# A change to a kernel

A Trainium2 kernel in Tile for eight cores. Each change is traced through the code before it is run; then its result is given, and at the end why.

## The reference

~~~python
import math
import jax, jax.numpy as jnp
from jax import lax
import numpy as np
D_MODEL = 1024
BATCH = 1
SEQ = 1024
DEPTH = 1
SSM_GROUP = 16
SSM_WIDTH = D_MODEL // 2
SSM_GROUPS = SSM_WIDTH // SSM_GROUP
SSM_STATE = 64
CONV_WIDTH = D_MODEL
CONV_K = 3
D_FF = 4 * D_MODEL
NORM_EPS = 1e-6
DT_MIN = 1e-3
DT_MAX = 1e-1
SPLIT_SIZES = (SSM_WIDTH, CONV_WIDTH, CONV_WIDTH, CONV_WIDTH, D_MODEL, D_MODEL)
IN_COLS = sum(SPLIT_SIZES)
SPLIT_POINTS = tuple(int(v) for v in np.cumsum(SPLIT_SIZES)[:-1])
kernel_name = "hybrid_s5_shortconv_gated_block"
def rmsnorm(x, g):
    xf = x.astype(jnp.float32)
    var = jnp.mean(xf * xf, axis=-1, keepdims=True)
    return (xf * lax.rsqrt(var + NORM_EPS) * g.astype(jnp.float32)).astype(x.dtype)
def _ssm_combine(e1, e2):
    a1r, a1i, b1r, b1i = e1
    a2r, a2i, b2r, b2i = e2
    ar = a1r * a2r - a1i * a2i
    ai = a1r * a2i + a1i * a2r
    br = a2r * b1r - a2i * b1i + b2r
    bi = a2r * b1i + a2i * b1r + b2i
    return (ar, ai, br, bi)
def s5_branch(u, lam_re, lam_im, log_dt, b_re, b_im, c_re, c_im, d_skip):
    f32 = jnp.float32
    bsz, seq, _ = u.shape
    uf = u.astype(f32).reshape(bsz, seq, SSM_GROUPS, SSM_GROUP)
    lr = lam_re.astype(f32)
    li = lam_im.astype(f32)
    dt = jnp.exp(log_dt.astype(f32))[:, None]
    mag = jnp.exp(lr * dt)
    ab_re = mag * jnp.cos(li * dt)
    ab_im = mag * jnp.sin(li * dt)
    er = ab_re - 1.0
    ei = ab_im
    den = lr * lr + li * li
    q_re = (er * lr + ei * li) / den
    q_im = (ei * lr - er * li) / den
    br = b_re.astype(f32)
    bi = b_im.astype(f32)
    bb_re = q_re[..., None] * br - q_im[..., None] * bi
    bb_im = q_re[..., None] * bi + q_im[..., None] * br
    bu_re = jnp.einsum('gnc,bsgc->bsgn', bb_re, uf)
    bu_im = jnp.einsum('gnc,bsgc->bsgn', bb_im, uf)
    a_re = jnp.broadcast_to(ab_re[None, None], (1, seq, SSM_GROUPS, SSM_STATE))
    a_im = jnp.broadcast_to(ab_im[None, None], (1, seq, SSM_GROUPS, SSM_STATE))
    _, _, s_re, s_im = lax.associative_scan(_ssm_combine, (a_re, a_im, bu_re, bu_im), axis=1)
    y = (jnp.einsum('gcn,bsgn->bsgc', c_re.astype(f32), s_re)
         - jnp.einsum('gcn,bsgn->bsgc', c_im.astype(f32), s_im))
    y = y + d_skip.astype(f32).reshape(SSM_GROUPS, SSM_GROUP) * uf
    return y.reshape(bsz, seq, SSM_WIDTH)
def causal_short_conv(v, w, b):
    seq = v.shape[1]
    vp = jnp.pad(v, ((0, 0), (CONV_K - 1, 0), (0, 0)))
    out = b
    for k in range(CONV_K):
        out = out + w[k] * vp[:, k:k + seq]
    return out
def mixer_block(xn, w_in, b_in, lam_re, lam_im, log_dt, b_re, b_im, c_re, c_im, d_skip,
                w_glu_a, w_glu_b, conv_w, conv_b, w_conv_out, w_out):
    proj = jnp.einsum('bsd,de->bse', xn, w_in) + b_in
    u_ssm, c_bgate, c_cgate, c_val, g_ssm, g_conv = jnp.split(proj, SPLIT_POINTS, axis=-1)
    y_ssm = s5_branch(u_ssm, lam_re, lam_im, log_dt, b_re, b_im, c_re, c_im, d_skip).astype(xn.dtype)
    z = jax.nn.gelu(y_ssm)
    y_a = jnp.einsum('bse,ed->bsd', z, w_glu_a) * jax.nn.sigmoid(jnp.einsum('bse,ed->bsd', z, w_glu_b))
    y_b = jnp.einsum('bse,ed->bsd', c_bgate * causal_short_conv(c_cgate * c_val, conv_w, conv_b), w_conv_out)
    merged = jax.nn.sigmoid(g_ssm) * y_a + jax.nn.sigmoid(g_conv) * y_b
    return jnp.einsum('bsd,de->bse', merged, w_out)
def squared_relu_mlp(xn, w_ff1, w_ff2):
    h = jax.nn.relu(jnp.einsum('bsd,df->bsf', xn, w_ff1))
    return jnp.einsum('bsf,fd->bsd', h * h, w_ff2)
def setup_float32(seed: int = 0) -> dict:
    key = jax.random.key(0)
    ks = jax.random.split(key, 24)
    L, D, G, N, C = DEPTH, D_MODEL, SSM_GROUPS, SSM_STATE, SSM_GROUP
    nrm = jax.random.normal
    x = nrm(ks[0], (BATCH, SEQ, D), jnp.float32)
    norm_mix_g = 1.0 + 0.02 * nrm(ks[1], (L, D), jnp.float32)
    w_in = nrm(ks[2], (L, D, IN_COLS), jnp.float32) * D ** -0.5
    b_in = 0.02 * nrm(ks[3], (L, IN_COLS), jnp.float32)
    n_idx = jnp.arange(N, dtype=jnp.float32)
    lam_re = -0.5 + 0.01 * nrm(ks[4], (L, G, N), jnp.float32)
    lam_im = math.pi * n_idx[None, None, :] + 0.01 * nrm(ks[5], (L, G, N), jnp.float32)
    log_dt = jax.random.uniform(ks[6], (L, G), jnp.float32, math.log(DT_MIN), math.log(DT_MAX))
    ssm_b_re = nrm(ks[7], (L, G, N, C), jnp.float32) * (2.0 * C) ** -0.5
    ssm_b_im = nrm(ks[8], (L, G, N, C), jnp.float32) * (2.0 * C) ** -0.5
    ssm_c_re = nrm(ks[9], (L, G, C, N), jnp.float32) * (2.0 * N) ** -0.5
    ssm_c_im = nrm(ks[10], (L, G, C, N), jnp.float32) * (2.0 * N) ** -0.5
    ssm_d = 1.0 + 0.1 * nrm(ks[11], (L, SSM_WIDTH), jnp.float32)
    w_glu_a = nrm(ks[12], (L, SSM_WIDTH, D), jnp.float32) * SSM_WIDTH ** -0.5
    w_glu_b = nrm(ks[13], (L, SSM_WIDTH, D), jnp.float32) * SSM_WIDTH ** -0.5
    conv_w = nrm(ks[14], (L, CONV_K, CONV_WIDTH), jnp.float32) * CONV_K ** -0.5
    conv_b = 0.02 * nrm(ks[15], (L, CONV_WIDTH), jnp.float32)
    w_conv_out = nrm(ks[16], (L, CONV_WIDTH, D), jnp.float32) * CONV_WIDTH ** -0.5
    w_out = nrm(ks[17], (L, D, D), jnp.float32) * D ** -0.5
    norm_mlp_g = 1.0 + 0.02 * nrm(ks[18], (L, D), jnp.float32)
    w_ff1 = nrm(ks[19], (L, D, D_FF), jnp.float32) * D ** -0.5
    w_ff2 = nrm(ks[20], (L, D_FF, D), jnp.float32) * D_FF ** -0.5
    norm_final_g = 1.0 + 0.02 * nrm(ks[21], (D,), jnp.float32)
    return {"x": x, "norm_mix_g": norm_mix_g, "w_in": w_in, "b_in": b_in,
            "lam_re": lam_re, "lam_im": lam_im, "log_dt": log_dt,
            "ssm_b_re": ssm_b_re, "ssm_b_im": ssm_b_im, "ssm_c_re": ssm_c_re, "ssm_c_im": ssm_c_im,
            "ssm_d": ssm_d, "w_glu_a": w_glu_a, "w_glu_b": w_glu_b,
            "conv_w": conv_w, "conv_b": conv_b, "w_conv_out": w_conv_out, "w_out": w_out,
            "norm_mlp_g": norm_mlp_g, "w_ff1": w_ff1, "w_ff2": w_ff2, "norm_final_g": norm_final_g}
def reference_float32(x, norm_mix_g, w_in, b_in, lam_re, lam_im, log_dt, ssm_b_re, ssm_b_im, ssm_c_re, ssm_c_im,
              ssm_d, w_glu_a, w_glu_b, conv_w, conv_b, w_conv_out, w_out, norm_mlp_g, w_ff1, w_ff2,
              norm_final_g):
    h = x
    for l in range(DEPTH):
        xn = rmsnorm(h, norm_mix_g[l])
        h = h + mixer_block(xn, w_in[l], b_in[l], lam_re[l], lam_im[l], log_dt[l],
                            ssm_b_re[l], ssm_b_im[l], ssm_c_re[l], ssm_c_im[l], ssm_d[l],
                            w_glu_a[l], w_glu_b[l], conv_w[l], conv_b[l], w_conv_out[l], w_out[l])
        xn = rmsnorm(h, norm_mlp_g[l])
        h = h + squared_relu_mlp(xn, w_ff1[l], w_ff2[l])
    return rmsnorm(h, norm_final_g)
_drawn_inputs = setup_float32
def setup_float32(seed=0):
    import zlib
    import numpy as np
    out = dict(_drawn_inputs(seed))
    spreads = {}
    factors = {'norm_mix_g': 2.848,
     'b_in': 3.038,
     'lam_re': 64.0,
     'lam_im': 36.264,
     'log_dt': 37.088,
     'ssm_b_re': 51.328,
     'ssm_b_im': 50.624,
     'ssm_c_re': 50.64,
     'ssm_c_im': 50.968,
     'conv_b': 21.055,
     'norm_mlp_g': 12.02,
     'norm_final_g': 7.613,
     'ssm_d': 8.0}
    for name, (base, spread) in spreads.items():
        noise = np.random.default_rng([zlib.crc32(name.encode()), seed]).standard_normal(out[name].shape)
        drawn = base * np.exp(spread * noise) if base else spread * noise
        out[name] = __import__('jax').numpy.asarray(drawn.astype(out[name].dtype))
    for name, factor in factors.items():
        out[name] = (out[name] * factor).astype(out[name].dtype)
    return out
def setup_inputs():
    return {k: jnp.asarray(v).astype(jnp.bfloat16) for k, v in setup_float32(0).items()}
def reference(**inputs):
    out = reference_float32(**{k: v.astype(jnp.float32) for k, v in inputs.items()})
    return jax.tree.map(lambda v: v.astype(jnp.bfloat16), out)
~~~

## The kernel

This version passes the check below. Parts that the changes do not touch are left out, as marked.

~~~python
import contextlib
import concourse.bass as bass
import concourse.tile as tile
from concourse import mybir
from concourse.libnrt import (
    PhysicalAddress,
    get_dma_mask_from_physical,
    logical_to_physical_core_id,
)
from concourse.masks import make_identity
BF = mybir.dt.bfloat16
F32 = mybir.dt.float32
AF = mybir.ActivationFunctionType
OP = mybir.AluOpType
POOL = mybir.EngineType.Pool
ORDERED = {mybir.EngineType.SP, mybir.EngineType.PE, mybir.EngineType.Activation, mybir.EngineType.DVE, POOL}
EPS = 1e-6
MAGIC = 12582912.0
TWO_PI = 6.283185307179586
KEEP = {
    "x_own", "cols", "g_fin", "w_ga", "w_gb", "w_co", "w_o", "w_f1", "x_tl", "pairs", "z_mine", "z_all",
    "c_mine", "c_all", "g_mine", "g_all", "xg", "ident", "sqrt_eps", "colt",
}
def input_shard_spec():
    every = ("core_a", "core_b", "hbm")
    return {
        "lam_re": (None, every, None),
        "lam_im": (None, every, None),
        "log_dt": (None, every),
        "ssm_b_re": (None, every, None, None),
        "ssm_b_im": (None, every, None, None),
        "ssm_c_re": (None, every, None, None),
        "ssm_c_im": (None, every, None, None),
        "ssm_d": (None, every),
        "conv_w": (None, None, every),
        "conv_b": (None, every),
        "w_ff1": (None, None, "hbm"),
        "w_ff2": (None, "hbm", None),
    }
def _peer(arm, rank):
    lg = arm.logical - arm.logical % 8 + rank
    phys = logical_to_physical_core_id(lg, arm.node_id_4, trn_type="TRN2")
    pa = PhysicalAddress.from_phys(phys)
    return pa, get_dma_mask_from_physical(arm.pa.phys, phys)
def kernel(tc: tile.TileContext, ins: dict, outs: list) -> None:
    nc = tc.nc
    out = outs[0]
    v, s, g, te, sy = nc.vector, nc.scalar, nc.gpsimd, nc.tensor, nc.sync
    pid = sy.partition_id()
    pid_g = g.partition_id()
    with (
        tc.tile_pool(name="sb", bufs=1) as sb,
        tc.tile_pool(name="ps", bufs=1, space=bass.MemoryType.PSUM) as pp,
        contextlib.ExitStack() as early_stack,
    ):
        early = early_stack.enter_context(tc.tile_pool(name="early", bufs=1))
        def T(name, shape, dt=BF):
            return (sb if name in KEEP else early).tile(shape, dt, name=name)
        def PS(tag, shape, dt, bufs):
            return pp.tile(shape, dt, name=tag, tag=tag, bufs=bufs)
# ... lines 61 to 63 left out
        w_in = T("w_in", [128, 8, 704])
        rows = T("rows", [16, 128])
        rowt = T("rowt", [22, 128])
        ldt = T("ldt", [128, 4])
        cnat = T("cnat", [64, 2, 2, 64])
        ynat = T("ynat", [128, 2, 4, 16])
# ... lines 70 to 75 left out
        w_o = T("w_o", [128, 8, 1024])
        w_f1 = T("w_f1", [128, 8, 2048])
        z_mine = T("z_mine", [128, 4, 128])
        z_all = T("z_all", [128, 4, 128])
        c_mine = T("c_mine", [128, 8, 128])
        c_all = T("c_all", [128, 8, 128])
        g_mine = T("g_mine", [128, 2, 8, 128])
        g_all = T("g_all", [128, 8, 2, 128])
        cols = T("cols", [128, 16], F32)
        colt = T("colt", [128, 22], F32)
        g_mix = lambda k: cols[:, k : k + 1]
        lam_re, lam_im = cols[:, 8:12], cols[:, 12:16]
        tcol = lambda i: colt[:, i : i + 1]
        xT_own = [T("xT_own%d" % i, [128, 2, 128]) for i in range(4)]
        xT = [T("xT%d" % i, [128, 8, 2, 128]) for i in range(4)]
        xg = T("xg", [128, 8, 128])
        diag = T("diag", [128, 128])
        ssq = T("ssq", [128, 2], F32)
        rstd = T("rstd", [128, 1], F32)
        warm = T("warm", [128, 512])
        ident = T("ident", [128, 128])
# ... lines 97 to 99 left out
        sqrt_eps = T("sqrt_eps", [128, 1], F32)
        V0, V1, V2, V3, V4, V5, V6, V7, NK = 0, 9, 18, 26, 34, 42, 50, 51, 52
        kv = T("kv", [128, NK], F32)
# ... lines 103 to 114 left out
        def load_lam(e, i, nm):
            e.dma_start(
                out=rows[8 + 4 * i : 12 + 4 * i, :].rearrange("g (h n) -> g h n", h=2),
                in_=ins[nm][0].unsqueeze(1).to_broadcast([4, 2, 64]),
            )
        load_lam(s, 0, "lam_re")
        load_lam(s, 1, "lam_im")
        s.dma_start(out=rows[0:8, :], in_=ins["norm_mix_g"][0].rearrange("(k p) -> k p", p=128))
        s.dma_start(out=ldt[:], in_=ins["log_dt"][0].partition_broadcast(128))
        sy.dma_start(out=x_own[:], in_=xsrc[:, bass.ds(pid, 1), :])
        def load_w(i, base):
            sy.dma_start(
                out=w_in[:, :, 64 + 128 * i : 192 + 128 * i],
                in_=wsrc[:, :, bass.ds(pid * 128 + base, 128)],
            )
        sy.dma_start(out=w_in[:, :, 0:64], in_=wsrc[:, :, bass.ds(pid * 64, 64)])
        load_w(1, 1536)
        sy.dma_start(out=rowt[0:8, :], in_=ins["norm_mlp_g"][0].rearrange("(k p) -> k p", p=128))
        sy.dma_start(out=rowt[13:16, :], in_=ins["conv_w"][0])
        sy.dma_start(out=rowt[16:17, :], in_=ins["conv_b"][:, :])
        for i, cn in enumerate(("ssm_c_re", "ssm_c_im")):
            sy.dma_start(
                out=cnat[:, i, :, :],
                in_=ins[cn][0].rearrange("g c n -> (g c) n").unsqueeze(1).to_broadcast([64, 2, 64]),
            )
        for i, bn in enumerate(("ssm_b_re", "ssm_b_im")):
            for h in range(2):
                sy.dma_start(out=ynat[64 * h : 64 * h + 64, i, :, :], in_=ins[bn][0].rearrange("g n c -> n g c"))
        def load_rowt():
            g.dma_start(
                out=rowt[17:21, :].rearrange("g (t a) -> g t a", t=8),
                in_=ins["ssm_d"][0].rearrange("(g a) -> g a", a=16).unsqueeze(1).to_broadcast([4, 8, 16]),
            )
            g.dma_start(
                out=rowt[11:13, :],
                in_=ins["b_in"][0, 3584:5632].rearrange("(r i p) -> i r p", i=2, p=128)[:, bass.ds(pid_g, 1), :],
            )
            g.dma_start(
                out=rowt[21:22, :].rearrange("o (h n) -> o h n", h=2),
                in_=ins["b_in"][0:1, bass.ds(pid_g * 64, 64)].unsqueeze(1).to_broadcast([1, 2, 64]),
            )
            g.dma_start(
                out=rowt[8:11, :],
                in_=ins["b_in"][0, 512:3584].rearrange("(i r p) -> i r p", i=3, p=128)[:, bass.ds(pid_g, 1), :],
            )
        def load_tail():
            for n in range(4):
                a = slice(256 * n, 256 * n + 256)
                g.dma_start(
                    out=x_tl[32 * n : 32 * n + 32, :, :],
                    in_=xsrc[:, bass.ds(pid_g, 1), a].rearrange("(b q) o d -> q b (o d)", b=4),
                )
                g.dma_start(out=g_fin[32 * n : 32 * n + 32, :], in_=ins["norm_final_g"][a].partition_broadcast(32))
        def touch(t):
            g.memset(t, 0.0)
        def load_late_w_in():
            touch(w_in[0:1, 0, 320:321])
            load_w(2, 2560)
            load_w(0, 512)
            sy.dma_start(out=w_in[:, :, 448:704], in_=wsrc[:, :, bass.ds(pid * 256 + 3584, 256)])
        def load_glu():
            for dst, name in ((w_gb, "w_glu_b"), (w_ga, "w_glu_a")):
                src = ins[name][0].rearrange("(r g a) d -> g r a d", r=8, g=4)
                for gi in range(4):
                    sy.dma_start(out=dst[:, gi, :], in_=src[gi])
        def load_k8(dst, name, gate):
            src = ins[name][0].rearrange("(k p) d -> p k d", p=128)
            for k in range(8):
                if gate:
                    touch(dst[0:1, k, 0:1])
                sy.dma_start(out=dst[:, k, :], in_=src[:, k, :])
        f1src = ins["w_ff1"][0].rearrange("(k p) f -> p k f", p=128)
        def load_f1(n, gate):
            for i in range(n[0], n[1]):
                h, k = divmod(i, 8)
                a = slice(1024 * h, 1024 * h + 1024)
                if gate:
                    g.memset(w_f1[0:1, k, a.start : a.start + 1], 0.0)
                sy.dma_start(out=w_f1[:, k, a], in_=f1src[:, k, a])
        def xTh(half, k):
            return xT[k % 4][:, 4 * half : 4 * half + 4, k // 4, :]
        def project(half, col):
            ps = PS("mm", [128, 512], F32, 5)
            for k in range(8):
                te.matmul(ps[:], w_in[:, k, col : col + 128], xTh(half, k), start=k == 0, stop=k == 7)
            return ps
        p4 = lambda ps: ps[:].rearrange("p (t c) -> p t c", t=4)
        def gate(ps, half, i):
            s.activation(g_mine[:, i, 4 * half : 4 * half + 4, :], p4(ps), AF.Sigmoid, bias=tcol(11 + i))
        cg = T("cg", [128, 8, 128])
        cb_ = T("cbg", [128, 8, 128])
        halves = [slice(0, 4), slice(4, 8)]
        def conv_gate(half, ps):
            s.activation(cg[:, halves[half], :], p4(ps), AF.Identity, bias=tcol(9))
        def conv_value(half, ps):
            v.scalar_tensor_tensor(out=vbuf[:, 2 + 4 * half : 6 + 4 * half, :], in0=p4(ps), scalar=tcol(10), in1=cg[:, halves[half], :], op0=OP.add, op1=OP.mult)
        def conv_out_gate(half):
            ps = project(half, 64)
            s.activation(cb_[:, halves[half], :], p4(ps), AF.Identity, bias=tcol(8))
        dt_t, lrdt, theta, turns = small("dt_t"), small("lrdt"), small("theta"), small("turns")
        f1, f8, f8r, rho = small("f1"), small("f8"), small("f8r"), small("rho")
        den, dn2 = small("den"), small("dn2")
        cyc = T("cyc", [128, 4, NK], F32)
        cyr = T("cyr", [128, 4, NK], F32)
        ex = T("ex", [128, 4, NK], F32)
# ... lines 220 to 233 left out
        C3 = TWO_PI - C1 - C2
        pair_of = lambda t: t.unsqueeze(2).to_broadcast([128, 4, 2])
        per_col = lambda t: t[:].unsqueeze(2).to_broadcast([128, 4, NK])
        per_group = lambda t: t[:].unsqueeze(1).to_broadcast([128, 4, NK])
        def ts(o, i, a, op0, b=None, op1=None):
            if op1 is None:
                v.tensor_scalar(out=o, in0=i, scalar1=a, scalar2=None, op0=op0)
            else:
                v.tensor_scalar(out=o, in0=i, scalar1=a, scalar2=b, op0=op0, op1=op1)
        def reduce_angle(c):
            v.scalar_tensor_tensor(out=theta[:], in0=turns[:], scalar=-c, in1=theta[:], op0=OP.mult, op1=OP.add)
        def rot_fraction(i):
            v.scalar_tensor_tensor(out=rot[:, i], in0=rot[:, i], scalar=-MAGIC, in1=base[:], op0=OP.add, op1=OP.subtract)
        def rot_sine(i):
            s.activation(rot[:, i], rot[:, i], AF.Sin, scale=-W2PI, bias=rb[:, i : i + 1])
        def cmul(e, out_t, n, x1, x2, v1, v2, tag):
            t1 = early.tile([128, 4, n, 16], F32, name=tag + "1", tag=tag + "1", bufs=1)
            t2 = early.tile([128, 4, n, 16], F32, name=tag + "2", tag=tag + "2", bufs=1)
            for tt, xx, vi in ((t1, x1, v1), (t2, x2, v2)):
                a = xx.unsqueeze(2).to_broadcast([128, 4, n, 16])
                b = pwr[:, :, vi : vi + n].unsqueeze(3).to_broadcast([128, 4, n, 16])
                e.tensor_tensor(out=tt[:], in0=a, in1=b, op=OP.mult)
            e.tensor_tensor(out=fl(out_t), in0=fl(t1), in1=fl(t2), op=OP.add)
        def warm_up(n):
            for _ in range(n):
                te.matmul(psw_[:], warm[:, 0:128], warm[:], start=True, stop=True)
        with tc.collective(
            replica_groups=[list(range(8))],
            shared_outs=[t[:] for t in xT] + [z_all[:], c_all[:], g_all[:]],
            sems=7,
        ) as cc:
            s_x = cc.sems[0:4]
            s_z, s_c, s_g = cc.sems[4:7]
            v.memset(warm[:], 0.0)
            v.memset(pw_exp[:], -0.5)
            make_identity(nc, ident[:])
            iota = lambda o, pat, base: g.iota(o, pattern=pat, base=base, channel_multiplier=0, allow_small_or_imprecise_dtypes=True)
            iota(kv[:, 0:18].rearrange("p (a b) -> p a b", a=2), [[0, 2], [1, 9]], 0)
            iota(kv[:, 18:34].rearrange("p (a b) -> p a b", a=2), [[0, 2], [1, 8]], 1)
            iota(kv[:, 34:50].rearrange("p (a b) -> p a b", a=2), [[0, 2], [-1, 8]], 7)
            iota(cidx[:], [[1, 128]], 0)
            v.memset(kv[:, 50:52], 1.0)
            phases = [(0.25, 0.5), (0.5, 0.75), (0.5, 0.25), (0.75, 0.5), (0.25, 0.0), (0.5, 0.25), (0.25, 0.25), (0.0, 0.0)]
            edges = [V0, V1, V2, V3, V4, V5, V6, V7, NK]
            for i, (a, b) in enumerate(phases):
                v.memset(ph[0:64, edges[i] : edges[i + 1]], a)
                v.memset(ph[64:128, edges[i] : edges[i + 1]], b)
# ... lines 281 to 299 left out
            xo = x_own[:, 0, :]
            s.activation(cg[:, 0:4].rearrange("p t c -> p (t c)"), xo[:, 512:1024], AF.Square, scale=1.0 / 32, accum_out=ssq[:, 1:2])
            v.scalar_tensor_tensor(
                out=cb_[:, 0:4].rearrange("p t c -> p (t c)"),
                in0=xo[:, 0:512],
                scalar=1.0 / 1024,
                in1=xo[:, 0:512],
                op0=OP.mult,
                op1=OP.mult,
                accum_out=ssq[:, 0:1],
            )
            s.activation(dt_t[:], ldt[:], AF.Exp)
            v.scalar_tensor_tensor(out=rstd[:], in0=ssq[:, 0:1], scalar=EPS, in1=ssq[:, 1:2], op0=OP.add, op1=OP.add)
            g.tensor_tensor(out=rstd[:], in0=rstd[:], in1=pw_exp[:, 0:1], op=OP.pow)
            v.tensor_tensor(out=theta[:], in0=lam_im, in1=dt_t[:], op=OP.mult)
            v.tensor_tensor(out=lrdt[:], in0=lam_re, in1=dt_t[:], op=OP.mult)
            pxg = [PS("mm", [128, 4, 128], BF, 5) for _ in range(2)]
            for k in range(8):
                te.transpose(pxg[k // 4][:, k % 4, :], xo[:, 128 * k : 128 * k + 128], ident[:])
            warm_up(2)
            ts(turns[:], theta[:], 1.0 / TWO_PI, OP.mult, MAGIC, OP.add)
            ts(turns[:], turns[:], -MAGIC, OP.add)
            reduce_angle(C1)
            reduce_angle(C2)
            v.tensor_scalar(out=diag[:], in0=ident[:], scalar1=rstd[:, 0:1], scalar2=None, op0=OP.mult)
            pf = [PS("tp", [128, 4, 128], F32, 3) for _ in range(2)]
            for k in range(8):
                te.matmul(pf[k // 4][:, k % 4, :], xo[:, 128 * k : 128 * k + 128], diag[:], start=True, stop=True)
            for i in range(4):
                v.tensor_scalar(out=xT_own[i][:, 0, :], in0=pf[0][:, i, :], scalar1=g_mix(i), scalar2=None, op0=OP.mult)
                s.activation(xT_own[i][:, 1, :], pf[1][:, i, :], AF.Copy, scale=g_mix(4 + i))
                inc = cc.remote_dma_broadcast_einops(xT[i][:], xT_own[i][:], remote_sem=s_x[i], repeat="R p k c -> S p R k c")
                cc.wait_inc(s_x[i], inc, acquire=[xT[i][:]])
            load_late_w_in()
            load_glu()
            load_k8(w_co, "w_conv_out", False)
            pcs = [PS("tp", [128, 64], BF, 3) for _ in range(2)]
            for i in range(2):
                te.transpose(pcs[i][:], cnat[:, i].rearrange("p h n -> p (h n)"), ident[0:64, 0:64])
            warm_up(5)
            pst = PS("tp", [128, 22], BF, 3)
            te.transpose(pst[:], rowt[:], ident[0:22, 0:22])
            warm_up(2)
            reduce_angle(C3)
            s.activation(rho[:], lrdt[:], AF.Exp, scale=8.0)
            v.tensor_tensor(out=ex[:], in0=per_col(lrdt), in1=per_group(kv), op=OP.mult)
            s.activation(ex[:], ex[:], AF.Exp)
            ts(f1[:], theta[:], 1.0 / TWO_PI, OP.mult, -0.5, OP.max)
            ts(f1[:], f1[:], 0.5, OP.min, 8.0, OP.mult)
            ts(f8r[:], f1[:], MAGIC, OP.add)
            ts(f8r[:], f8r[:], -MAGIC, OP.add)
            v.tensor_sub(f8[:], f1[:], f8r[:])
            ts(f1[:], f1[:], 0.125, OP.mult)
            g.tensor_tensor(
                out=base[:],
                in0=f8[:].unsqueeze(2).to_broadcast([128, 4, 128]),
                in1=cidx[:].unsqueeze(1).to_broadcast([128, 4, 128]),
                op=OP.mult,
            )
            v.tensor_tensor(out=cyc[:], in0=per_col(f1), in1=per_group(kv), op=OP.mult)
            v.tensor_tensor(out=cyc[:], in0=cyc[:], in1=per_group(ph), op=OP.add)
            ts(cyr[:], cyc[:], MAGIC, OP.add)
            v.scalar_tensor_tensor(out=cyc[:], in0=cyr[:], scalar=-MAGIC, in1=cyc[:], op0=OP.add, op1=OP.subtract)
            for i in range(2):
                s.activation(xc[:, i].rearrange("p g c -> p (g c)"), pcs[i][:], AF.Copy)
            s.activation(cyc[:], cyc[:], AF.Sin, scale=-6.2831845)
            v.tensor_copy(colt[:], pst[:])
            for k in range(8):
                s.activation(xg[:, k, :], pxg[k // 4][:, k % 4, :], AF.Copy, scale=tcol(k))
            v.tensor_tensor(out=den[:], in0=lam_re, in1=lam_re, op=OP.mult)
            v.tensor_tensor(out=dn2[:], in0=lam_im, in1=lam_im, op=OP.mult)
            v.tensor_tensor(out=den[:], in0=den[:], in1=dn2[:], op=OP.add)
            v.reciprocal(den[:], den[:])
            v.tensor_tensor(out=pwr[:], in0=cyc[:], in1=ex[:], op=OP.mult)
            ts(pwr[:, :, V6 : V6 + 1], pwr[:, :, V6 : V6 + 1], -1.0, OP.add)
            cmul(g, ca, 9, xc[:, 0], xc[:, 1], V0, V1, "ca")
            v.tensor_tensor(out=er[:], in0=pwr[:, :, V6 : V6 + 2], in1=pair_of(den[:]), op=OP.mult)
            v.tensor_tensor(out=q[:], in0=er[:], in1=pair_of(lam_re), op=OP.mult)
            v.tensor_tensor(out=q2[:], in0=er[:], in1=pair_of(lam_im), op=OP.mult)
            v.tensor_tensor(out=q[:, :, 0], in0=q[:, :, 0], in1=q2[:, :, 1], op=OP.add)
            v.tensor_tensor(out=q[:, :, 1], in0=q[:, :, 1], in1=q2[:, :, 0], op=OP.subtract)
            ts(rot[:, 0], base[:], ph2[:, 0:1], OP.add, MAGIC, OP.add)
            rot_fraction(0)
            rot_sine(0)
            qb = lambda i: q[:, :, i].unsqueeze(1).unsqueeze(3).to_broadcast([128, 2, 4, 16])
            v.tensor_tensor(out=bb[:], in0=ynat[:], in1=qb(0), op=OP.mult)
            v.tensor_tensor(out=bt[:], in0=ynat[:], in1=qb(1), op=OP.mult)
            ts(rot[:, 1], base[:], ph2[:, 1:2], OP.add, MAGIC, OP.add)
            v.tensor_tensor(out=bb[:, 0], in0=bb[:, 0], in1=bt[:, 1], op=OP.subtract)
            v.tensor_tensor(out=bb[:, 1], in0=bb[:, 1], in1=bt[:, 0], op=OP.add)
            rot_fraction(1)
            rot_sine(1)
            s.activation(preload[:], pw_exp[:, 0:1], AF.Gelu_apprx_tanh)
            g.tensor_copy(zwin[0:64, :, 112:128], bb[0:64, 0])
            g.tensor_copy(zwin[64:128, :, 112:128], bb[64:128, 1])
            cmul(v, wn, 8, bb[:, 0], bb[:, 1], V4, V5, "wn")
            for gi in range(4):
                ts(skip[:, gi, :], ident[:], tcol(17 + gi), OP.mult)
            psu = PS("mm", [128, 512], F32, 5)
            pcg = [PS("mm", [128, 512], F32, 5) for _ in range(2)]
            for k in (0, 4, 1, 5, 2, 6, 3, 7):
                for h in range(2):
                    te.matmul(
                        psu[64 * h : 64 * h + 64, :],
                        w_in[:, k, 0:64],
                        xTh(h, k),
                        start=k == 0,
                        stop=k == 7,
                        tile_position=(0, 64 * h),
                    )
                for h in range(2):
                    te.matmul(pcg[h][:], w_in[:, k, 192:320], xTh(h, k), start=k == 0, stop=k == 7)
            u_ct = early.tile([128, 4, 128], BF, name="u_ct", tag="u_p1", bufs=1)
            s.activation(u_ct[:], p4(psu), AF.Identity, bias=tcol(21))
            pcv = PS("mm", [128, 512], F32, 5)
            def value(k0, k1):
                for k in range(k0, k1):
                    te.matmul(pcv[:], w_in[:, k, 320:448], xTh(0, k), start=k == 0, stop=k == 7)
            wT = T("wT", [128, 4, 128])
            wTs = T("wTs", [128, 4, 128])
            ptw = PS("tp", [128, 4, 128], BF, 3)
            for gi in range(4):
                te.transpose(ptw[:, gi, :], wn[:, gi].rearrange("p t a -> p (t a)"), ident[:])
            value(0, 2)
            s.activation(wT[:], ptw[:], AF.Copy)
# ... lines 425 to 434 left out
            def direct(gi):
                te.matmul(psd[:, gi, :], ident[:], skip[:, gi, :], start=True, stop=False)
                for t in range(8):
                    te.matmul(
                        psd[:, gi, 16 * t : 128],
                        zwin[:, gi, 112 - 16 * t : 240 - 16 * t],
                        ca[:, gi, 0 : 8 - t, :].rearrange("p k a -> p (k a)"),
                        start=False,
                        stop=t == 7,
                    )
# ... lines 445 to 476 left out
            p1 = early.tile([128, 4, 128], BF, name="p1", tag="u_p1", bufs=1)
# ... lines 478 to 488 left out
            inc = cc.remote_dma_broadcast_einops(z_all[:], z_mine[:], remote_sem=s_z, rearrange="R (S a) g c -> S (R a) g c")
            load_k8(w_o, "w_out", True)
            cc.wait_inc(s_z, inc, acquire=[z_all[:]])
            v.tensor_copy(vbuf[:, 0:2, 1:128], vbuf[:, 8:10, 0:127])
            o1 = T("o1", [128, 8, 128], F32)
            o2 = T("o2", [128, 8, 128], F32)
            ts(o1[:], vbuf[:, 0:8, :], tcol(13), OP.mult, tcol(16), OP.add)
            v.scalar_tensor_tensor(out=o2[:], in0=vbuf[:, 1:9, :], scalar=tcol(14), in1=o1[:], op0=OP.mult, op1=OP.add)
            conv_out_gate(1)
            v.scalar_tensor_tensor(out=o1[:], in0=vbuf[:, 2:10, :], scalar=tcol(15), in1=o2[:], op0=OP.mult, op1=OP.add)
            v.tensor_tensor(out=c_mine[:], in0=o1[:], in1=cb_[:], op=OP.mult)
            inc = cc.remote_dma_broadcast_einops(c_all[:], c_mine[:], remote_sem=s_c, rearrange="R p S c -> S p R c")
            load_f1((0, 4), True)
            cc.wait_inc(s_c, inc, acquire=[c_all[:]])
            for half in range(2):
                for i in range(2):
                    gate(project(half, 448 + 128 * i), half, i)
            inc = cc.remote_dma_broadcast_einops(g_all[:], g_mine[:], remote_sem=s_g, rearrange="R p i S c -> S p R i c")
            load_f1((4, 16), True)
            cc.wait_inc(s_g, inc, acquire=[g_all[:]])
        early_stack.close()
        early = early_stack.enter_context(tc.tile_pool(name="late", bufs=1, reuse_waits="tile"))
        w_f2 = T("w_f2", [128, 16, 1024])
        src = ins["w_ff2"][0].rearrange("(k p) d -> p k d", p=128)
        for k in range(16):
            sy.dma_start(out=w_f2[:, k, :], in_=src[:, k, :])
        order.close()
        preload2 = T("preload2", [128, 1], F32)
# ... lines 517 to 522 left out
        with tc.collective(
            replica_groups=[list(range(8))],
            shared_outs=[hg_p[:], part_p[:]] + [rank0[:, b, 1:8] for b in range(4)],
            sems=7,
        ) as cc:
            s_h, s_p, s_f = cc.sems[0], cc.sems[1:3], cc.sems[3:7]
            stack = contextlib.ExitStack()
            stack.enter_context(tc.manual_schedule(engines=ORDERED - {POOL}))
            m_t = T("m_t", [128, 8, 128])
            ya = T("ya", [128, 8, 128], F32)
            gall = g_all[:].rearrange("p r i c -> p (r i) c")
            for b in range(2):
                psa = PS("mm", [128, 4, 128], F32, 5)
                psb = PS("mm", [128, 4, 128], F32, 5)
                for ps, w in ((psb, w_gb), (psa, w_ga)):
                    for j in range(4):
                        c0 = 512 * b + 128 * j
                        for k in range(4):
                            te.matmul(ps[:, j, :], w[:, k, c0 : c0 + 128], z_all[:, k, :], start=k == 0, stop=k == 3)
                sg = T("sg%d" % b, [128, 4, 128])
                s.activation(f3(sg[:]), f3(psb[:]), AF.Sigmoid)
                a = slice(4 * b, 4 * b + 4)
                v.tensor_tensor(out=sg[:], in0=sg[:], in1=gall[:, a, :], op=OP.mult)
                v.tensor_tensor(out=ya[:, a, :], in0=sg[:], in1=psa[:], op=OP.mult)
            s.activation(preload2[:], sg[:, 0, 0:1], AF.Sqrt)
            for b in range(2):
                psc = PS("mm", [128, 4, 128], F32, 5)
                for j in range(4):
                    c0 = 512 * b + 128 * j
                    for k in range(8):
                        te.matmul(psc[:, j, :], w_co[:, k, c0 : c0 + 128], c_all[:, k, :], start=k == 0, stop=k == 7)
                a = slice(4 * b, 4 * b + 4)
                yb = early.tile([128, 4, 128], F32, name="yb", tag="yb", bufs=1)
                v.tensor_tensor(out=yb[:], in0=psc[:], in1=gall[:, 8 + 4 * b : 12 + 4 * b, :], op=OP.mult)
                v.tensor_tensor(out=m_t[:, a, :], in0=yb[:], in1=ya[:, a, :], op=OP.add)
            mo = T("mo", [128, 8, 128])
            psos = [PS("mm", [128, 4, 128], F32, 5) for _ in range(2)]
            for kh in range(2):
                for b in range(2):
                    for j in range(4):
                        c0 = 512 * b + 128 * j
                        for k in range(4 * kh, 4 * kh + 4):
                            te.matmul(psos[b][:, j, :], w_o[:, k, c0 : c0 + 128], m_t[:, k, :], start=k == 0 and j == 0, stop=k == 7 and j == 3)
            for b in range(2):
                pso = psos[b]
# ... lines 568 to 571 left out
            for arm in tc.SwitchCoreId([POOL], n=256):
                pa, mask = _peer(arm, (arm.logical % 8) ^ 1)
                cc.remote_dma(hg_p[:], hg[:], remote_sem=s_h, pid=pa.pnc, routing_id=pa.rid, dma_engine_mask=mask)
                cc.wait_inc(s_h, mask.bit_count(), acquire=[hg_p[:]])
            h = T("h", [128, 4, 256], F32)
            sq = T("sqh", [128, 256])
# ... lines 578 to 580 left out
            def residual():
                for b in range(4):
                    for j in range(2):
                        for n in range(4):
                            te.transpose(pth[32 * n : 32 * n + 32, b, j, :], mo[:, 2 * n + j, 32 * b : 32 * b + 32], ident[:], tile_position=(0, 32 * n))
                for b in range(2):
                    a = slice(2 * b, 2 * b + 2)
                    v.tensor_tensor(out=f3(h[:, a]), in0=pth[:, a].rearrange("p a b c -> p (a b c)"), in1=f3(x_tl[:, a]), op=OP.add)
                for b in range(4):
                    s.activation(sq[:], h[:, b], AF.Square, accum_out=ssq_h[:, b : b + 1])
            def residual_scale():
                psh = PS("tp", [128, 4], F32, 3)
                te.matmul(psh[:], pairs[:], ssq_h[:], start=True, stop=True)
                v.tensor_scalar(out=inv_h[:], in0=psh[:], scalar1=1.0 / 1024, scalar2=EPS, op0=OP.mult, op1=OP.add)
                v.reciprocal(inv_h[:], inv_h[:])
            f_own = T("f_own", [128, 16, 128])
            f_par = T("f_par", [128, 16, 128])
            for src_t, dst_t, nm in ((hg, f_own, "a"), (hg_p, f_par, "b")):
                for b in range(4):
# ... lines 600 to 606 left out
                    r = early.tile([128, 4, 128], BF, name="relu", tag="relu", bufs=2)
# ... lines 608 to 611 left out
                    if nm == "a" and b == 2:
                        residual_scale()
            def ff2(f_t, b, hook=None):
                ps = PS("mm", [128, 256], F32, 5)
                for k in range(16):
# ... lines 617 to 628 left out
            for b in range(4):
                ps = ff2(f_par, b)
                s.activation(part[:, b, :], ps[:], AF.Copy)
                if b % 2 == 1:
                    a = slice(b - 1, b + 1)
                    for arm in tc.SwitchCoreId([POOL], n=256):
                        pa, mask = _peer(arm, (arm.logical % 8) ^ 1)
                        cc.remote_dma(part_p[:, a], part[:, a], remote_sem=s_p[b // 2], pid=pa.pnc, routing_id=pa.rid, dma_engine_mask=mask)
                        cc.wait_inc(s_p[b // 2], mask.bit_count(), acquire=[part_p[:, a]])
            ssf = T("ssf", [128, 4], F32)
            rf = T("rf", [128, 4], F32)
            def add_partner(b):
                v.scalar_tensor_tensor(out=h[:, b], in0=part_p[:, b], scalar=inv_h[:, b : b + 1], in1=h[:, b], op0=OP.mult, op1=OP.add)
            def add_own(b, ps):
                v.scalar_tensor_tensor(out=h[:, b], in0=ps[:], scalar=inv_h[:, b : b + 1], in1=h[:, b], op0=OP.mult, op1=OP.add)
                s.activation(sq[:], h[:, b], AF.Square, accum_out=ssf[:, b : b + 1])
            def finish(b):
# ... lines 646 to 652 left out
                for arm in tc.SwitchCoreId([POOL], n=256):
                    me = arm.logical % 8
                    if me == 0:
                        total = 0
                        for r in range(1, 8):
                            p = logical_to_physical_core_id(arm.logical + r, arm.node_id_4, trn_type="TRN2")
                            total += get_dma_mask_from_physical(p, arm.pa.phys).bit_count()
                        cc.wait_inc(s_f[b], total, acquire=[rank0[:, b, 1:8]])
                    else:
                        pa, mask = _peer(arm, 0)
# ... lines 663 to 679 left out
~~~

## The check

Each version is built for the chip and then run in the instruction-level simulator with its race detector on. The run must end, and the outputs must be finite and agree with the reference within bounds. A version can fail by a data race, a semaphore race, a deadlock, NaN or inf, wrong values, a read of memory that it has not written, or a refusal by the build. The simulator fills memory that was never written with NaN and refuses most reads of bytes that still belong to an earlier tile. Tile gives a tile its slot at its first write; tiles of one tag take their slots in the order in which the code first writes them, while other ready work may be reordered; a deadlock over slots is found when the kernel is built.

## Change 1, to the kernel above

~~~diff
--- before.py
+++ after.py
@@ -19,7 +19,7 @@
 TWO_PI = 6.283185307179586
 KEEP = {
     "x_own", "cols", "g_fin", "w_ga", "w_gb", "w_co", "w_o", "w_f1", "x_tl", "pairs", "z_mine", "z_all",
-    "c_mine", "c_all", "g_mine", "g_all", "xg", "ident", "sqrt_eps", "colt",
+    "c_mine", "c_all", "g_mine0", "g_mine1", "g_all0", "g_all1", "xg", "ident", "sqrt_eps", "colt",
 }
 def input_shard_spec():
     every = ("core_a", "core_b", "hbm")
@@ -79,8 +79,8 @@
         z_all = T("z_all", [128, 4, 128])
         c_mine = T("c_mine", [128, 8, 128])
         c_all = T("c_all", [128, 8, 128])
-        g_mine = T("g_mine", [128, 2, 8, 128])
-        g_all = T("g_all", [128, 8, 2, 128])
+        g_mine = [T("g_mine%d" % i, [128, 8, 128]) for i in range(2)]
+        g_all = [T("g_all%d" % i, [128, 8, 128]) for i in range(2)]
         cols = T("cols", [128, 16], F32)
         colt = T("colt", [128, 22], F32)
         g_mix = lambda k: cols[:, k : k + 1]
@@ -129,17 +129,18 @@
             )
         sy.dma_start(out=w_in[:, :, 0:64], in_=wsrc[:, :, bass.ds(pid * 64, 64)])
         load_w(1, 1536)
-        sy.dma_start(out=rowt[0:8, :], in_=ins["norm_mlp_g"][0].rearrange("(k p) -> k p", p=128))
-        sy.dma_start(out=rowt[13:16, :], in_=ins["conv_w"][0])
-        sy.dma_start(out=rowt[16:17, :], in_=ins["conv_b"][:, :])
         for i, cn in enumerate(("ssm_c_re", "ssm_c_im")):
             sy.dma_start(
                 out=cnat[:, i, :, :],
                 in_=ins[cn][0].rearrange("g c n -> (g c) n").unsqueeze(1).to_broadcast([64, 2, 64]),
             )
-        for i, bn in enumerate(("ssm_b_re", "ssm_b_im")):
+        def load_b(e, i, bn):
             for h in range(2):
-                sy.dma_start(out=ynat[64 * h : 64 * h + 64, i, :, :], in_=ins[bn][0].rearrange("g n c -> n g c"))
+                e.dma_start(out=ynat[64 * h : 64 * h + 64, i, :, :], in_=ins[bn][0].rearrange("g n c -> n g c"))
+        load_b(sy, 0, "ssm_b_re")
+        sy.dma_start(out=rowt[0:8, :], in_=ins["norm_mlp_g"][0].rearrange("(k p) -> k p", p=128))
+        sy.dma_start(out=rowt[13:16, :], in_=ins["conv_w"][0])
+        sy.dma_start(out=rowt[16:17, :], in_=ins["conv_b"][:, :])
         def load_rowt():
             g.dma_start(
                 out=rowt[17:21, :].rearrange("g (t a) -> g t a", t=8),
@@ -200,7 +201,7 @@
             return ps
         p4 = lambda ps: ps[:].rearrange("p (t c) -> p t c", t=4)
         def gate(ps, half, i):
-            s.activation(g_mine[:, i, 4 * half : 4 * half + 4, :], p4(ps), AF.Sigmoid, bias=tcol(11 + i))
+            s.activation(g_mine[i][:, 4 * half : 4 * half + 4, :], p4(ps), AF.Sigmoid, bias=tcol(11 + i))
         cg = T("cg", [128, 8, 128])
         cb_ = T("cbg", [128, 8, 128])
         halves = [slice(0, 4), slice(4, 8)]
@@ -259,11 +260,11 @@
                 te.matmul(psw_[:], warm[:, 0:128], warm[:], start=True, stop=True)
         with tc.collective(
             replica_groups=[list(range(8))],
-            shared_outs=[t[:] for t in xT] + [z_all[:], c_all[:], g_all[:]],
-            sems=7,
+            shared_outs=[t[:] for t in xT] + [z_all[:], c_all[:], g_all[0][:], g_all[1][:]],
+            sems=8,
         ) as cc:
             s_x = cc.sems[0:4]
-            s_z, s_c, s_g = cc.sems[4:7]
+            s_z, s_c, s_g = cc.sems[4], cc.sems[5], cc.sems[6:8]
             v.memset(warm[:], 0.0)
             v.memset(pw_exp[:], -0.5)
             make_identity(nc, ident[:])
@@ -309,6 +310,7 @@
                 accum_out=ssq[:, 0:1],
             )
             s.activation(dt_t[:], ldt[:], AF.Exp)
+            load_b(s, 1, "ssm_b_im")
             v.scalar_tensor_tensor(out=rstd[:], in0=ssq[:, 0:1], scalar=EPS, in1=ssq[:, 1:2], op0=OP.add, op1=OP.add)
             g.tensor_tensor(out=rstd[:], in0=rstd[:], in1=pw_exp[:, 0:1], op=OP.pow)
             v.tensor_tensor(out=theta[:], in0=lam_im, in1=dt_t[:], op=OP.mult)
@@ -318,10 +320,12 @@
                 te.transpose(pxg[k // 4][:, k % 4, :], xo[:, 128 * k : 128 * k + 128], ident[:])
             warm_up(2)
             ts(turns[:], theta[:], 1.0 / TWO_PI, OP.mult, MAGIC, OP.add)
+            v.tensor_tensor(out=ex[:], in0=per_col(lrdt), in1=per_group(kv), op=OP.mult)
             ts(turns[:], turns[:], -MAGIC, OP.add)
+            v.tensor_scalar(out=diag[:], in0=ident[:], scalar1=rstd[:, 0:1], scalar2=None, op0=OP.mult)
             reduce_angle(C1)
             reduce_angle(C2)
-            v.tensor_scalar(out=diag[:], in0=ident[:], scalar1=rstd[:, 0:1], scalar2=None, op0=OP.mult)
+            reduce_angle(C3)
             pf = [PS("tp", [128, 4, 128], F32, 3) for _ in range(2)]
             for k in range(8):
                 te.matmul(pf[k // 4][:, k % 4, :], xo[:, 128 * k : 128 * k + 128], diag[:], start=True, stop=True)
@@ -333,23 +337,44 @@
             load_late_w_in()
             load_glu()
             load_k8(w_co, "w_conv_out", False)
+            warm_up(5)
             pcs = [PS("tp", [128, 64], BF, 3) for _ in range(2)]
             for i in range(2):
                 te.transpose(pcs[i][:], cnat[:, i].rearrange("p h n -> p (h n)"), ident[0:64, 0:64])
-            warm_up(5)
+            warm_up(2)
+            s.activation(rho[:], lrdt[:], AF.Exp, scale=8.0)
+            s.activation(ex[:], ex[:], AF.Exp)
+            ts(f1[:], theta[:], 1.0 / TWO_PI, OP.mult, -0.5, OP.max)
+            v.tensor_tensor(out=den[:], in0=lam_re, in1=lam_re, op=OP.mult)
+            ts(f1[:], f1[:], 0.5, OP.min, 8.0, OP.mult)
+            v.tensor_tensor(out=dn2[:], in0=lam_im, in1=lam_im, op=OP.mult)
+            ts(f8r[:], f1[:], MAGIC, OP.add)
+            v.tensor_tensor(out=den[:], in0=den[:], in1=dn2[:], op=OP.add)
+            ts(f8r[:], f8r[:], -MAGIC, OP.add)
+            v.reciprocal(den[:], den[:])
+            v.tensor_sub(f8[:], f1[:], f8r[:])
+            ts(f1[:], f1[:], 0.125, OP.mult)
+            psu = PS("mm", [128, 512], F32, 5)
+            pcg = [PS("mm", [128, 512], F32, 5) for _ in range(2)]
+            def first_pass(i):
+                for k in (i, i + 4):
+                    for h in range(2):
+                        te.matmul(
+                            psu[64 * h : 64 * h + 64, :],
+                            w_in[:, k, 0:64],
+                            xTh(h, k),
+                            start=k == 0,
+                            stop=k == 7,
+                            tile_position=(0, 64 * h),
+                        )
+                for k in (i, i + 4):
+                    for h in range(2):
+                        te.matmul(pcg[h][:], w_in[:, k, 192:320], xTh(h, k), start=k == 0, stop=k == 7)
+            first_pass(0)
             pst = PS("tp", [128, 22], BF, 3)
             te.transpose(pst[:], rowt[:], ident[0:22, 0:22])
-            warm_up(2)
-            reduce_angle(C3)
-            s.activation(rho[:], lrdt[:], AF.Exp, scale=8.0)
-            v.tensor_tensor(out=ex[:], in0=per_col(lrdt), in1=per_group(kv), op=OP.mult)
-            s.activation(ex[:], ex[:], AF.Exp)
-            ts(f1[:], theta[:], 1.0 / TWO_PI, OP.mult, -0.5, OP.max)
-            ts(f1[:], f1[:], 0.5, OP.min, 8.0, OP.mult)
-            ts(f8r[:], f1[:], MAGIC, OP.add)
-            ts(f8r[:], f8r[:], -MAGIC, OP.add)
-            v.tensor_sub(f8[:], f1[:], f8r[:])
-            ts(f1[:], f1[:], 0.125, OP.mult)
+            for i in range(1, 4):
+                first_pass(i)
             g.tensor_tensor(
                 out=base[:],
                 in0=f8[:].unsqueeze(2).to_broadcast([128, 4, 128]),
@@ -363,13 +388,6 @@
             for i in range(2):
                 s.activation(xc[:, i].rearrange("p g c -> p (g c)"), pcs[i][:], AF.Copy)
             s.activation(cyc[:], cyc[:], AF.Sin, scale=-6.2831845)
-            v.tensor_copy(colt[:], pst[:])
-            for k in range(8):
-                s.activation(xg[:, k, :], pxg[k // 4][:, k % 4, :], AF.Copy, scale=tcol(k))
-            v.tensor_tensor(out=den[:], in0=lam_re, in1=lam_re, op=OP.mult)
-            v.tensor_tensor(out=dn2[:], in0=lam_im, in1=lam_im, op=OP.mult)
-            v.tensor_tensor(out=den[:], in0=den[:], in1=dn2[:], op=OP.add)
-            v.reciprocal(den[:], den[:])
             v.tensor_tensor(out=pwr[:], in0=cyc[:], in1=ex[:], op=OP.mult)
             ts(pwr[:, :, V6 : V6 + 1], pwr[:, :, V6 : V6 + 1], -1.0, OP.add)
             cmul(g, ca, 9, xc[:, 0], xc[:, 1], V0, V1, "ca")
@@ -378,6 +396,9 @@
             v.tensor_tensor(out=q2[:], in0=er[:], in1=pair_of(lam_im), op=OP.mult)
             v.tensor_tensor(out=q[:, :, 0], in0=q[:, :, 0], in1=q2[:, :, 1], op=OP.add)
             v.tensor_tensor(out=q[:, :, 1], in0=q[:, :, 1], in1=q2[:, :, 0], op=OP.subtract)
+            v.tensor_copy(colt[:], pst[:])
+            for k in range(8):
+                s.activation(xg[:, k, :], pxg[k // 4][:, k % 4, :], AF.Copy, scale=tcol(k))
             ts(rot[:, 0], base[:], ph2[:, 0:1], OP.add, MAGIC, OP.add)
             rot_fraction(0)
             rot_sine(0)
@@ -395,20 +416,6 @@
             cmul(v, wn, 8, bb[:, 0], bb[:, 1], V4, V5, "wn")
             for gi in range(4):
                 ts(skip[:, gi, :], ident[:], tcol(17 + gi), OP.mult)
-            psu = PS("mm", [128, 512], F32, 5)
-            pcg = [PS("mm", [128, 512], F32, 5) for _ in range(2)]
-            for k in (0, 4, 1, 5, 2, 6, 3, 7):
-                for h in range(2):
-                    te.matmul(
-                        psu[64 * h : 64 * h + 64, :],
-                        w_in[:, k, 0:64],
-                        xTh(h, k),
-                        start=k == 0,
-                        stop=k == 7,
-                        tile_position=(0, 64 * h),
-                    )
-                for h in range(2):
-                    te.matmul(pcg[h][:], w_in[:, k, 192:320], xTh(h, k), start=k == 0, stop=k == 7)
             u_ct = early.tile([128, 4, 128], BF, name="u_ct", tag="u_p1", bufs=1)
             s.activation(u_ct[:], p4(psu), AF.Identity, bias=tcol(21))
             pcv = PS("mm", [128, 512], F32, 5)
@@ -498,14 +505,14 @@
             v.scalar_tensor_tensor(out=o1[:], in0=vbuf[:, 2:10, :], scalar=tcol(15), in1=o2[:], op0=OP.mult, op1=OP.add)
             v.tensor_tensor(out=c_mine[:], in0=o1[:], in1=cb_[:], op=OP.mult)
             inc = cc.remote_dma_broadcast_einops(c_all[:], c_mine[:], remote_sem=s_c, rearrange="R p S c -> S p R c")
-            load_f1((0, 4), True)
+            load_f1((0, 3), True)
             cc.wait_inc(s_c, inc, acquire=[c_all[:]])
-            for half in range(2):
-                for i in range(2):
+            for i in range(2):
+                for half in range(2):
                     gate(project(half, 448 + 128 * i), half, i)
-            inc = cc.remote_dma_broadcast_einops(g_all[:], g_mine[:], remote_sem=s_g, rearrange="R p i S c -> S p R i c")
-            load_f1((4, 16), True)
-            cc.wait_inc(s_g, inc, acquire=[g_all[:]])
+                inc = cc.remote_dma_broadcast_einops(g_all[i][:], g_mine[i][:], remote_sem=s_g[i], rearrange="R p S c -> S p R c")
+                load_f1(((3, 5), (5, 16))[i], True)
+                cc.wait_inc(s_g[i], inc, acquire=[g_all[i][:]])
         early_stack.close()
         early = early_stack.enter_context(tc.tile_pool(name="late", bufs=1, reuse_waits="tile"))
         w_f2 = T("w_f2", [128, 16, 1024])
@@ -530,7 +537,7 @@
             stack.enter_context(tc.manual_schedule(engines=ORDERED - {POOL}))
             m_t = T("m_t", [128, 8, 128])
             ya = T("ya", [128, 8, 128], F32)
-            gall = g_all[:].rearrange("p r i c -> p (r i) c")
+            by_r = lambda t: t.rearrange("p (r i) c -> p r i c", i=2)
             for b in range(2):
                 psa = PS("mm", [128, 4, 128], F32, 5)
                 psb = PS("mm", [128, 4, 128], F32, 5)
@@ -542,9 +549,11 @@
                 sg = T("sg%d" % b, [128, 4, 128])
                 s.activation(f3(sg[:]), f3(psb[:]), AF.Sigmoid)
                 a = slice(4 * b, 4 * b + 4)
-                v.tensor_tensor(out=sg[:], in0=sg[:], in1=gall[:, a, :], op=OP.mult)
                 v.tensor_tensor(out=ya[:, a, :], in0=sg[:], in1=psa[:], op=OP.mult)
             s.activation(preload2[:], sg[:, 0, 0:1], AF.Sqrt)
+            for i in range(2):
+                a = by_r(ya[:])[:, :, i, :]
+                v.tensor_tensor(out=a, in0=a, in1=g_all[i][:, 0:4, :], op=OP.mult)
             for b in range(2):
                 psc = PS("mm", [128, 4, 128], F32, 5)
                 for j in range(4):
@@ -553,7 +562,8 @@
                         te.matmul(psc[:, j, :], w_co[:, k, c0 : c0 + 128], c_all[:, k, :], start=k == 0, stop=k == 7)
                 a = slice(4 * b, 4 * b + 4)
                 yb = early.tile([128, 4, 128], F32, name="yb", tag="yb", bufs=1)
-                v.tensor_tensor(out=yb[:], in0=psc[:], in1=gall[:, 8 + 4 * b : 12 + 4 * b, :], op=OP.mult)
+                for i in range(2):
+                    v.tensor_tensor(out=by_r(yb[:])[:, :, i, :], in0=by_r(psc[:])[:, :, i, :], in1=g_all[i][:, 4 + 2 * b : 6 + 2 * b, :], op=OP.mult)
                 v.tensor_tensor(out=m_t[:, a, :], in0=yb[:], in1=ya[:, a, :], op=OP.add)
             mo = T("mo", [128, 8, 128])
             psos = [PS("mm", [128, 4, 128], F32, 5) for _ in range(2)]
~~~

### Trace

1. The diff in order.
   - KEEP, `g_mine`, `g_all`: each [128,2,8,128] or [128,8,2,128] tile becomes two [128,8,128] tiles.
   - Loads: the three `rowt` loads move behind `cnat` and half of `ynat`; `load_b(s, 1, "ssm_b_im")` goes to the ACT queue after `dt_t`.
   - `gate` writes `g_mine[i]`.
   - Collective: four `xT`, `z_all`, `c_all`, two `g_all`; `sems=8`.
   - `ex`, `diag`, `reduce_angle(C3)`, `rho`, `f1`, `f8`, `den` move earlier.
   - `psu` and `pcg` (tag "mm") are allocated earlier; `first_pass(0)` precedes the `pst` transpose; `colt` and `xg` move after `q`.
   - The gate broadcast is split over `s_g[0]`, `s_g[1]`; `load_f1` ranges change.
   - Late phase: `gall` goes; gates are applied through `by_r` views.

2. Names. `T` picks the pool with `name in KEEP`. "g_mine0", "g_mine1", "g_all0", "g_all1" are all in KEEP, so all live in `sb` and survive `early_stack.close()`. Bytes per partition: old 2*8*128*2 = 4096 each; new 2*2048 = 4096. No growth.

3. `rowt` and `ynat`. Are all bytes written before the reads? `rowt` rows 0:8, 8:11, 11:13, 13:16, 16:17, 17:21, 21:22 still have one load each, and these loads are traced before `pst` is. `ynat` index 0 comes from SP and index 1 from ACT, both halves h; first read is `bb`, far later. The DMA skill page allows plain copies from SP or ACT, and Tile puts the waits on the tile's accesses. The two queues write disjoint slices. Closed.

4. Arithmetic moves. `ex` reads `lrdt` (written two DVE operations earlier) and `kv` (written at the start). It sits between the two `turns` operations and touches neither. `diag` reads `rstd` after the Pool `pow`. The order C1, C2, C3 on `theta` is kept, and `f1` reads `theta` after C3. `den` needs only `cols`, already read for `theta`; `reciprocal` still precedes `er`. Values are unchanged.

5. Accumulation in `first_pass`. The trips use k = (0,4), (1,5), (2,6), (3,7). `start` is met at k=0, the first write of each group; `stop` at k=7, the last. `xTh(h, k)` reads `xT[k % 4]`, so trip i needs only `xT[i]`, whose `wait_inc` is already traced. Weights 0:64 and 192:320 come from the SP loads before the collective. The two halves of `psu` are output partitions 0:64 and 64:128, hence different quadrants; by the Trainium skill's PSUM page a start clears bits only in the bank and quadrants it writes. `pcg[0]` and `pcg[1]` have their own tiles. The `pst` transpose between trips writes a "tp" tile, another bank. No partial sum is cleared.

6. Slots of "mm", 5 buffers. Now `pxg` is still held when `psu` and `pcg` are first written, because `xg` reads `pxg` later. Question: can `pcg[1]` wait for `pxg[0]`, whose release needs `colt`, which needs `pst`, which stands behind `first_pass(0)` on PE? Count: pxg0, pxg1, psu, pcg0, pcg1 = 5. It fits exactly. The sixth, `pcv`, takes the slot of `pxg[0]`, released by the ACT copies k=0..3; these need `colt`, and `pst` is before `pcv` on PE. No cycle among printed tiles.

7. `psw_` is allocated in left-out lines. If it has tag "mm", it is a sixth. Its last printed use is `warm_up(2)` just before `first_pass(0)`, so its slot would be free for `pcg[1]` after that, unless a left-out later line calls `warm_up` again. If it has tag "tp", the five above stand. Which it is cannot be settled from the printed lines; no printed line forms a cycle.

8. Slots of "tp", 3 buffers. `pf` 2, `pcs` 2, `pst` 1. `pf` is released by the `xT_own` evacuations, traced before `pcs`. `pst` takes a slot of `pf`, or at worst one of `pcs`, released by the `xc` copies. ACT reaches `xc` after `rho` and `ex`, none of which wait on `pst`. DVE reaches `colt` after `pwr`, `er`, `q`, which need the `cyc` sine, ahead of `xg` on ACT. So ACT sine, DVE `pwr` and `q`, DVE `colt`, ACT `xg` is a chain and not a loop.

9. First use of `colt`. `tcol` readers in the printed lines: `xg` (0..7), `skip` (17..20), `u_ct` (21), convolution and gates later. All are traced after the moved `tensor_copy`. `rot` uses `ph2`, not `colt`. Good.

10. Does `first_pass(0)` before `pst` block a peer? Sending `xT` depends on `pf` and DVE/ACT evacuations, all ahead. Every core sends its four pieces before PE needs a peer's. No cross-core wait loop.

11. Gate broadcasts. `cc.sems` is cut as 0:4, 4, 5, 6:8: eight in all, each for one transfer. Trip i=0: halves 0 and 1 write `g_mine[0][:, 0:4]` and `[:, 4:8]`, then the broadcast, `load_f1((3,5))`, wait. Trip i=1: the same with `g_mine[1]` and (5,16). Each semaphore has one broadcast and one wait with that broadcast's `inc`. Each core sends trip 0 before waiting on trip 0, so nothing circles. The pattern "R p S c -> S p R c" and both shapes equal those of `c_all`, so slot R holds rank R's block. `load_f1` ranges 0..3, 3..5, 5..16 cover all 16.

12. Late indices. Core r holds gate columns 256r and on, so block 2r+i comes from `g_all[i]` at r. Old SSM blocks 0..7 are r = 0..3. New: `by_r(ya)[:, :, i, :]` is [128,4,128], blocks 2r+i, times `g_all[i][:, 0:4]`. Matches. Old conv blocks 8+4b..12+4b are r = 4+2b, 5+2b; b=0 gives 4:6, b=1 gives 6:8, matching `4 + 2 * b : 6 + 2 * b`, with [128,2,128] on every operand. `ya` is multiplied in place on identical elements before `m_t` reads it. The yb product has one PSUM input, legal for VectorE.

13. `preload2` takes Sqrt of `sg` now before the gate product: a sigmoid, positive and finite. `sg` is rounded once less, so precision does not suffer.

14. Weighing. No certain fault appears. The riskiest access is the first write of `pcg[1]` with `pxg` held; the count 2+1+2 = 5 against `bufs` 5 closes it on the printed tiles. What remains is `psw_` in the left-out lines, a possible slot deadlock, and the eighth semaphore, for which the Trainium skill's 256 per core is ample. The forecast is that the version passes.

Verdict before the run: it passes the check (chance of passing: 82 in 100).

### Result

The version passed the check.

## Why change 1 passed

A near version gave wrong values:

~~~text
AssertionError: relative error 8.345704e-01 > 2e-2
assert 0.8345703777440815 < 0.02
~~~

From that version to this one:

~~~diff
--- before.py
+++ after.py
@@ -538,4 +538,5 @@
             m_t = T("m_t", [128, 8, 128])
             ya = T("ya", [128, 8, 128], F32)
+            by_r = lambda t: t.rearrange("p (r i) c -> p r i c", i=2)
             for b in range(2):
                 psa = PS("mm", [128, 4, 128], F32, 5)
@@ -549,7 +550,9 @@
                 s.activation(f3(sg[:]), f3(psb[:]), AF.Sigmoid)
                 a = slice(4 * b, 4 * b + 4)
-                v.tensor_tensor(out=sg[:], in0=sg[:], in1=g_all[0][:, a, :], op=OP.mult)
                 v.tensor_tensor(out=ya[:, a, :], in0=sg[:], in1=psa[:], op=OP.mult)
             s.activation(preload2[:], sg[:, 0, 0:1], AF.Sqrt)
+            for i in range(2):
+                a = by_r(ya[:])[:, :, i, :]
+                v.tensor_tensor(out=a, in0=a, in1=g_all[i][:, 0:4, :], op=OP.mult)
             for b in range(2):
                 psc = PS("mm", [128, 4, 128], F32, 5)
@@ -560,5 +563,6 @@
                 a = slice(4 * b, 4 * b + 4)
                 yb = early.tile([128, 4, 128], F32, name="yb", tag="yb", bufs=1)
-                v.tensor_tensor(out=yb[:], in0=psc[:], in1=g_all[1][:, 4 * b : 4 * b + 4, :], op=OP.mult)
+                for i in range(2):
+                    v.tensor_tensor(out=by_r(yb[:])[:, :, i, :], in0=by_r(psc[:])[:, :, i, :], in1=g_all[i][:, 4 + 2 * b : 6 + 2 * b, :], op=OP.mult)
                 v.tensor_tensor(out=m_t[:, a, :], in0=yb[:], in1=ya[:, a, :], op=OP.add)
             mo = T("mo", [128, 8, 128])
~~~

The riskiest point is the late indexing. The change splits the gates by i, so `g_all[i]` has one block per rank R, and a channel block of `ya` or `yb` must be found as 2R+i. In the kernel before the change, `gall` rearranged "p r i c -> p (r i) c" did this, so blocks 0 to 7 gated `ya` and 8 to 15 gated `yb`.

After the change, `by_r(ya[:])[:, :, i, :]` takes blocks i, 2+i, 4+i, 6+i and multiplies them by `g_all[i][:, 0:4, :]`, ranks 0 to 3. The `yb` line pairs the same view with `g_all[i][:, 4 + 2 * b : 6 + 2 * b, :]`, ranks 4, 5 and then 6, 7.

The near version used `g_all[0][:, a, :]` for all of `ya` and `g_all[1][:, 4 * b : 4 * b + 4, :]` for `yb`, as if i chose the branch. All shapes agree, so nothing refuses it. Block j of `ya` should take rank j // 2, index j % 2, but took rank j, index 0: only block 0 is right. For `yb`, block j needs rank 4 + j // 2, index j % 2, and took rank j, index 1: only block 7 is right. The run reported `relative error 8.345704e-01 > 2e-2`. The rule comes from the code: the rearrange and the column slice `pid * 256 + 3584`.

On a chip. No chip run of this version is shown, and a pass in the simulator leaves that open.

The trace in hindsight. The forecast was right. Step 12 decided it, deriving block 2r+i and checking both slices. Step 10 has a false "Every core sends its four pieces before PE needs a peer's": `xT_own[i]` are four separate sends, and `first_pass(0)` needs only `xT[0]`; the no-loop finding stands, since no `xT_own[i]` send needs a peer's piece. Step 14 names the `pcg[1]` slot as riskiest; the near version's fault was in the indices of step 12. Step 7 rested on left-out lines, the tag of `psw_`; the passing build settles that no slot deadlock was found, without showing the tag.

To carry over. When a gathered tile with axes (rank, i) is split into one tile per i, recompute for each consumer which rank and i a flat block means, since wrong blocks can have equal shapes and fail only by value.
